# A change to a kernel

A Trainium2 kernel in Tile. Each change is traced through the code before it is run; then its result is given, and at the end why.

## The inputs

From the reference program:

~~~python
D_MODEL = 2048
BATCH = 1
SEQ = 256
DEPTH = 1
DEC_BATCH = 8
DEC_SEQ = 4
PAST_LEN = 2048
PAGE_SIZE = 128
LRU_WIDTH = D_MODEL // 2
LRU_BLOCKS = 8
LRU_BS = LRU_WIDTH // LRU_BLOCKS
LRU_C = 8.0
CONV_W = 4
GLA_HEADS = 4
GLA_DK = D_MODEL // 4 // GLA_HEADS
GLA_DV = D_MODEL // 2 // GLA_HEADS
GLA_RANK = 16
GLA_TAU = 16.0
GLA_CHUNK = 64
MLSTM_HEADS = 4
MLSTM_WIDTH = D_MODEL // 2
MLSTM_DH = MLSTM_WIDTH // MLSTM_HEADS
MLSTM_QKV_BS = 4
MLSTM_NB = MLSTM_WIDTH // MLSTM_QKV_BS
MLSTM_CHUNK = 64
D_FF = 4 * D_MODEL
N_BRANCH = 3
EPS = 1e-6
SPLIT_SIZES = (LRU_WIDTH, GLA_HEADS * GLA_DK, GLA_HEADS * GLA_DK, GLA_HEADS * GLA_DV, GLA_RANK,
               GLA_HEADS * GLA_DV, MLSTM_WIDTH, MLSTM_WIDTH, 2 * MLSTM_HEADS, N_BRANCH * D_MODEL)
D_IN = (LRU_WIDTH + 2 * GLA_HEADS * GLA_DK + 2 * GLA_HEADS * GLA_DV + GLA_RANK
        + 2 * MLSTM_WIDTH + 2 * MLSTM_HEADS + N_BRANCH * D_MODEL)
kernel_name = 'hybrid_rglru_gla_mlstm_decoder_step'
~~~

The reference program's inputs, by name, type and shape:

~~~text
x_prompt: float32 [1, 256, 2048]
x_sample: float32 [8, 4, 2048]
c_prompt: float32 [1, 2048]
c_sample: float32 [8, 2048]
state_lru_h: float32 [1, 8, 1024]
state_lru_conv: float32 [1, 8, 3, 1024]
state_gla: float32 [1, 8, 4, 128, 256]
state_mlstm_C: float32 [1, 8, 4, 256, 256]
state_mlstm_n: float32 [1, 8, 4, 256]
state_mlstm_m: float32 [1, 8, 4]
state_mlstm_conv: float32 [1, 8, 3, 1024]
w_ada: float32 [1, 2048, 12288]
b_ada: float32 [1, 12288]
g_norm1: float32 [1, 2048]
g_norm2: float32 [1, 2048]
w_in: float32 [1, 2048, 12312]
lru_conv_w: float32 [1, 4, 1024]
lru_conv_b: float32 [1, 1024]
lru_w_a: float32 [1, 8, 128, 128]
lru_b_a: float32 [1, 1024]
lru_w_x: float32 [1, 8, 128, 128]
lru_b_x: float32 [1, 1024]
lru_lam: float32 [1, 1024]
gla_w_g2: float32 [1, 16, 512]
gla_b_g: float32 [1, 512]
gla_g_norm: float32 [1, 256]
ml_conv_w: float32 [1, 4, 1024]
ml_conv_b: float32 [1, 1024]
ml_w_q: float32 [1, 256, 4, 4]
ml_w_k: float32 [1, 256, 4, 4]
ml_w_v: float32 [1, 256, 4, 4]
ml_b_if: float32 [1, 8]
ml_g_norm: float32 [1, 256]
w_br_lru: float32 [1, 1024, 2048]
w_br_gla: float32 [1, 1024, 2048]
w_br_ml: float32 [1, 1024, 2048]
w_out: float32 [1, 2048, 2048]
w_ff1: float32 [1, 2048, 8192]
w_ff2: float32 [1, 8192, 2048]
g_final: float32 [2048]
~~~

## The kernel

This version passes the check below. Parts that the changes do not touch are left out, as marked.

~~~python
import math
from contextlib import ExitStack, nullcontext
import concourse.bass as bass
import concourse.tile as tile
from concourse import mybir
from concourse._compat import with_exitstack
F32 = mybir.dt.float32
F32R = mybir.dt.float32r
AF = mybir.ActivationFunctionType
ALU = mybir.AluOpType
AX = mybir.AxisListType
P = 128
D = 2048
KT = D // P
NP = 256
NB = 8
TS = 4
NS = NB * TS
N = NP + NS
EPS = 1e-6
BIG = 3.4028235e38
SH1, SC1, GT1, SH2, SC2, GT2 = range(6)
NPRE = 3
CONSTS = [("ident", 128), ("eye", 32), ("bcol", 8), ("smask", 32), ("slo", 32),
          ("glo", 128), ("causal", 128), ("bdm", 128), ("hsel", 4), ("head", 4), ("half", 2)]
PARAMS = [("lcw", 32), ("lcb", 8), ("mcw", 32), ("mcb", 8), ("ba", 8), ("bx", 8), ("lam", 8),
# ... lines 27 to 29 left out
def _offsets(spec):
    off, at = {}, 0
    for n, w in spec:
        off[n] = (at, w)
        at += w
    return off, at
COFF, CW = _offsets(CONSTS)
POFF, PW = _offsets(PARAMS)
B_LRU, B_Q, B_GATE, B_MX, B_MO, B_MG = 0, 2, 6, 8, 10, 12
@with_exitstack
def trunk(ctx, tc, io):
    nc = tc.nc
    PSUM = bass.MemoryType.PSUM
    V, S, G, T, Q = nc.vector, nc.scalar, nc.gpsimd, nc.tensor, nc.sync
    cp = ctx.enter_context(tc.tile_pool(name="cp", bufs=1))
    big = ctx.enter_context(tc.tile_pool(name="big", bufs=1))
    wp = ctx.enter_context(tc.tile_pool(name="wp", bufs=3))
    sp = ctx.enter_context(tc.tile_pool(name="sp", bufs=2))
    pm = ctx.enter_context(tc.tile_pool(name="pm", bufs=4, space=PSUM))
    px = ctx.enter_context(tc.tile_pool(name="px", bufs=2, space=PSUM))
    pi = ctx.enter_context(tc.tile_pool(name="pi", bufs=1, space=PSUM))
    pa = ctx.enter_context(tc.tile_pool(name="pa", bufs=1, space=PSUM))
    ring = ctx.enter_context(tc.tile_pool(name="ring", bufs=1))
    ctx.enter_context(tc.manual_schedule(engines={mybir.EngineType.SP}))
    uid = [0]
    def nm(s):
        uid[0] += 1
        return f"{s}_{uid[0]}"
    def slot(i, dt=F32):
        return big.tile([P, 8, N], dt, tag=f"s{i}", name=nm(f"s{i}"))
    def flat(t):
        return t.rearrange("p a n -> p (a n)")
    def misc():
        return px.tile([P, 512], F32, tag="px", name=nm("px"))
    def longp():
        return pi.tile([P, 512], F32, tag="pi", name=nm("pi"))
    def sc(shape, tag, bufs=2):
        return sp.tile(shape, F32, tag=tag, name=nm(tag), bufs=bufs)
    con = cp.tile([P, CW], F32, tag="con", name="con")
    par = cp.tile([P, PW], F32, tag="par", name="par")
    G.dma_start(par, io["par"])
    def C(n):
        a, w = COFF[n]
        return con[:, a:a + w]
    def Pm(n):
        a, w = POFF[n]
        return par[:, a:a + w]
    ident, eye = C("ident"), C("eye")
    ones = cp.tile([P, P], F32, tag="ones", name="ones")
    V.memset(ones, 1.0)
    eps = cp.tile([P, 1], F32, tag="eps", name="eps")
    V.memset(eps, EPS)
    def row(n):
        return sp.tile([P, N], F32, tag=f"r_{n}", name=nm("row"), bufs=1)
    def t288(dt=F32):
        return sp.tile([P, N], dt, tag="t288", name=nm("t288"), bufs=5)
    def resets(t, val, one, step):
        G.memset(t, one)
        G.memset(t[:, 0:NP:step], val)
        G.memset(t[:, NP:N:TS], val)
        return t
    def head_bcast(p, r, w=N):
        def f(h):
            T.matmul(p[:, 0:w], ident[:, 32 * h:32 * h + 1].to_broadcast([P, P]), r[:, 0:w], start=True, stop=True)
        return f
    at = {"raw": (None,), "hi": (None,), "lo": (None,), "n": 0}
    bufs = {"raw": 3, "hi": 3, "lo": 3}
    def weight_tile(kind):
        i = at[kind][at["n"] % len(at[kind])]
        dt = F32 if kind == "raw" else F32R
        if i is None:
            return wp.tile([P, 1024], dt, tag=kind, name=nm(kind), bufs=bufs[kind])
        if i == "st":
            return sp.tile([P, 1028], dt, tag="st", name=nm("st"), bufs=2)[:, 0:1024]
        return flat(slot(i, dt))[:, 0:1024]
    def weight_tiles():
        at["n"] += 1
        return [weight_tile(n) for n in ("raw", "hi", "lo")]
    def stream(w, blk, act, kt, evac, g0=0, width=512, ahead=True, k0=0, kg=2, behind=None):
        nm_t = width // P
        pss = [pm.tile([P, 512], F32, tag="mm", name=nm("mm")) for _ in range(nm_t)]
        for g in range(k0 // kg, kt // kg):
            with tc.high_priority() if ahead else nullcontext():
                raw, hi, lo = (t.rearrange("p (k m) -> p k m", k=kg) for t in weight_tiles())
                Q.dma_start(raw, w[blk, g0 + g].rearrange("p (k m) -> p k m", k=kg))
                pace["hi"] = S.activation(hi, raw, AF.Copy)
                with tc.issue_after(behind.ins) if behind and g == 0 else nullcontext():
                    pace["lo"] = V.tensor_tensor(out=lo, in0=raw, in1=hi.bitcast(F32), op=ALU.subtract)
            def part(m, kk, i):
                k = kg * g + kk
                ps, ms = pss[m][:, :N], slice(m * P, (m + 1) * P)
                xh, xl = act(k)
                w, x = ((hi, xh), (hi, xl), (lo, xh))[i]
                pace["last"] = T.matmul(ps, w[:, kk, ms], x, start=k == k0 and i == 0, stop=k == kt - 1 and i == 2)
            if behind and g == 0:
                for i in range(3):
                    for kk in range(kg):
                        for m in range(nm_t):
                            with tc.issue_after(pace["last"].ins) if pace["last"] else nullcontext():
                                part(m, kk, i)
                yield
                continue
            for m in range(nm_t):
                for kk in range(kg):
                    for i in range(3):
                        part(m, kk, i)
                if g == kt // kg - 1:
                    with tc.high_priority():
                        evac(m, pss[m][:, :N])
            yield
    pace = {"every": (), "n": 0, "last": None}
    def every(p, skip=0):
        pace.update(every=p.split(), n=-skip)
    def run(gen):
        for _ in gen:
            if pace["every"]:
                if pace["n"] >= 0:
                    step(pace["every"][pace["n"] % len(pace["every"])])
                pace["n"] += 1
            for g in list(side):
                with tc.high_priority(), ExitStack() as behind:
                    for e in ("last", "lo", "hi", "prod"):
                        behind.enter_context(tc.issue_after(pace[e].ins))
                    if next(g, side) is side:
                        side.remove(g)
    side = []
    def beside(g):
        side.append(g)
        return g
    def finish(g):
        while g in side:
            if next(g, side) is side:
                side.remove(g)
    ct, th9 = (t288()[:, 0:KT * 9].rearrange("p (k c) -> p k c", k=KT) for _ in range(2))
    Q.dma_start(ct, io["ct"])
    S.activation(th9, ct, AF.Tanh, scale=0.5)
    V.scalar_tensor_tensor(th9, th9, 1.0, ct, ALU.add, ALU.mult)
    silc = cp.tile([P, KT * 9 + 23], F32, tag="silc", name="silc")
    V.memset(silc[:, KT * 9:], 0.0)
    V.tensor_scalar(silc[:, 0:KT * 9].rearrange("p (k c) -> p k c", k=KT), th9, 0.5, None, ALU.mult)
    mod = cp.tile([P, 6, KT, 9], F32, tag="mod", name="mod")
    modf = mod.rearrange("p j k c -> p (j k c)")
    bada = Pm("bada").rearrange("p (j k) -> p j k", j=6)
    def by_feature(ps, h, n):
        t = t288()[:, 0:n]
        V.transpose(t, ps[:, 256 * h:256 * h + n])
        return t.rearrange("p (m c) -> p m c", c=32)
    slots = {"ids": (None,), "n": 1, "queue": Q}
    halves_of = {}
    def raw_tile():
        i = slots["ids"][slots["n"] % len(slots["ids"])]
        slots["n"] += 1
        if i is None:
            return [ring.tile([P, 2048], F32, tag="ag", name=nm("ag"))]
        if i in ("xh", "xl"):
            if i not in halves_of:
                halves_of[i] = flat(big.tile([P, KT, N], F32, tag=i, name=nm(i)))[:, 0:4096].rearrange("p (i m) -> p i m", i=2), [0, 1]
# ... lines 187 to 189 left out
        if i == "st":
            return [sp.tile([P, 1028], F32, tag="st", name=nm("st"), bufs=2)[:, 0:1024] for _ in range(2)]
        return [flat(slot(i))[:, 0:2048]]
    def cond_product(name, load, each, cols, stat, finish):
        acc_ = []
        def products(raw, q):
            if not acc_:
                acc_.append(pa.tile([P, 512], F32, tag="pa", name=nm("pa")))
            ps = acc_[0]
            for i in range(each):
                k = each * q + i
                n = each // len(raw)
                views = [raw[i // n][:, cols * (i % n):cols * (i % n) + cols]] if n else raw
                w = cols // len(views)
                for h, v in enumerate(views):
                    v = v.rearrange("p (m j f) -> p j m f", j=4, f=32)
                    for j in range(4):
                        pace["prod"] = T.matmul(ps[32 * j:32 * j + 32, h * w // 4:(h + 1) * w // 4], stat(k), v[:, j],
                                                start=k == 0 and h == 0, stop=k == KT - 1, skip_group_check=True)
        def end():
            hs = range(-(-cols // 1024))
            with tc.high_priority():
                pvs = [by_feature(acc_[0], h, min(256, cols // 4 - 256 * h)) for h in hs]
            for h in hs:
                with tc.high_priority():
                    finish(h, pvs[h])
        n = KT // each
        for q in range(n):
            def ld(q=q):
                raw = raw_tile()
                load(raw, q)
                return raw
            yield name, ld, lambda raw, q=q: products(raw, q), end if q == n - 1 else None
    def ada_finish(kind, n=8):
        def finish(h, pv):
            r = slice(n * h, n * h + n)
            o = mod[:, kind, r, :]
            V.tensor_tensor(out=o, in0=pv[:, :, 0:9], in1=bada[:, kind, r].unsqueeze(2).to_broadcast([P, n, 9]), op=ALU.add)
            if kind in (SC1, SC2):
                gg = Pm("g1" if kind == SC1 else "g2")
                V.scalar_tensor_tensor(o, o, 1.0, gg[:, r].unsqueeze(2).to_broadcast([P, n, 9]), ALU.add, ALU.mult)
        return finish
    wada = {k: io["wada"][i] for i, k in enumerate((SH1, GT1, SH2, SC2, GT2))}
    def silu_c(k):
        return silc[:, 9 * k:9 * k + 32]
    def ada(kind):
        def load(raw, k):
            if len(raw) == 2:
                for h in range(2):
                    slots["queue"].dma_start(raw[h], wada[kind][h, k])
            else:
                slots["queue"].dma_start(raw[0].rearrange("p (h m) -> p h m", h=2), wada[kind][:, k].rearrange("h p m -> p h m"))
        return cond_product(kind, load, 1, 2048, silu_c, ada_finish(kind))
    def ada_half(name, kind, h):
        def load(raw, q):
            for i, r in enumerate(raw):
                n = 2 // len(raw)
                a = 2 * q + n * i
                slots["queue"].dma_start(r.rearrange("p (k m) -> p k m", k=n), wada[kind][h, a:a + n].rearrange("k p m -> p k m"))
        return cond_product(name, load, 2, 1024, silu_c, lambda _, pv: ada_finish(kind)(h, pv))
    def ada_quarter(name, h):
        def load(raw, q):
            n = 2048 // len(raw)
            for i, r in enumerate(raw):
                Q.dma_start(r, io["wsc"][h, q, :, n * i:n * i + n])
        return cond_product(name, load, 4, 512, silu_c, lambda _, pv: ada_finish(SC1, 4)(h, pv))
    def shift_product(dst, nb):
        def load(raw, k):
            slots["queue"].dma_start(raw[0][:, 0:512 * nb].rearrange("p (b m) -> p b m", b=nb),
                        io["win"][B_Q:B_Q + nb, k // 2, :, 512 * (k % 2):512 * (k % 2) + 512].rearrange("b p m -> p b m"))
        def add(h, o):
            n = o.shape[1]
            while h and shifts[0] in side:
                yield
            for m in range(n):
                d = dst[h][:, m, 0:NP]
                V.tensor_scalar(d, d, o[:, m, 0:1], None, ALU.add)
                yield
            d = smp(dst[h])[:, 0:n]
            G.tensor_tensor(out=d, in0=d, in1=o[:, :, 1:9].unsqueeze(3).to_broadcast([P, n, NB, TS]), op=ALU.add)
        def end(h, pv):
            o = sc([P, 8, 9], "cor")[:, 0:pv.shape[1]]
            V.tensor_copy(o, pv[:, :, 0:9])
            shifts.append(beside(add(h, o)))
        return cond_product("cor", load, 1, 512 * nb, lambda k: modf[:, (SH1 * KT + k) * 9:(SH1 * KT + k) * 9 + 32], end)
    done = set()
    held = []
    shifts = []
    def units():
        for h in range(4):
            yield from ada_quarter(f"sc{h}", h)
        yield from ada_half("sh0", SH1, 0)
        yield from ada_half("sh1", SH1, 1)
        yield from shift_product((qk, vv), NPRE)
        for k in (GT1, SH2, SC2, GT2):
            yield from ada(k)
    left = units()
    also = {}
    def load_one():
        u = next(left, None)
        if u:
            held.append((u[0], u[1](), u[2], u[3]))
    def visit(n=99):
        for _ in range(min(n, len(held))):
            name, raw, products, end = held.pop(0)
            products(raw)
            if end:
                end()
                done.add(name)
    def step(cs):
        for c in cs:
            if c == "L":
                load_one()
            elif c in "VF":
                with tc.high_priority(), tc.issue_after(pace["last"].ins):
                    visit(4 if c == "F" else 99)
            elif c in also:
                also[c]()
    def drain(n):
        while n not in done:
            if not held:
                load_one()
            visit()
    def sumsq(ps, x, k, s):
        if k == 0:
            S.activation(s, x, AF.Square)
            return
        sq = t288()
        pace["sq"] = S.activation(sq, x, AF.Square)
        if k < KT - 3:
            G.tensor_tensor(out=s, in0=s, in1=sq, op=ALU.add)
            sq = s
        elif k == KT - 3:
            pair.append(sq)
        elif k == KT - 2:
            V.tensor_tensor(out=sq, in0=sq, in1=pair.pop(), op=ALU.add)
        if k in (KT - 4, KT - 2, KT - 1):
            pace["sum"] = T.matmul(ps[:, :N], ones, sq, start=k == KT - 4, stop=k == KT - 1)
    pair = []
    def sumsq_last(ps, x, k, s):
        sq = s if k == 0 else t288()
        pace["sq"] = S.activation(sq, x, AF.Square)
        if 0 < k < KT - 4:
            G.tensor_tensor(out=s, in0=s, in1=sq, op=ALU.add)
        else:
            pair.append(sq)
        if k == KT - 1:
            with tc.issue_after(pace["last"].ins):
                for i, q in enumerate(pair):
                    T.matmul(ps[:, :N], ones, q, start=i == 0, stop=i == 4)
    def inv_sqrt(r, src, **ka):
        with tc.high_priority():
            t = t288()
            V.transpose(t, src)
            c = sc([P, N // 32], "rsc", 1)
            S.activation(c, t[:, 0:N:32], AF.Sqrt, **ka)
            V.reciprocal(c, c)
            V.transpose(r.rearrange("p (a b) -> p a b", b=32), c.unsqueeze(2).to_broadcast([P, N // 32, 32]))
        return r
    def rstd_of(ps):
        return inv_sqrt(row("lf"), ps[:, :N], bias=eps, scale=1.0 / D)
    def smp(a):
        return a[..., NP:N].rearrange("p k (b t) -> p k b t", b=NB)
    def split(dst_h, dst_l, src):
        n = src.shape[1]
        step = 2 if len(src.shape) == 3 else n
        for a in range(0, n, step):
            r = slice(a, min(a + step, n))
            S.activation(dst_h[:, r], src[:, r], AF.Copy)
            V.tensor_tensor(out=dst_l[:, r], in0=src[:, r], in1=dst_h[:, r].bitcast(F32), op=ALU.subtract)
    def halves(a, b):
        return lambda k: a[:, k, :] if k < 8 else b[:, k - 8, :]
# ... lines 362 to 365 left out
    xh = big.tile([P, KT, N], F32R, tag="xh", name="xh1")
    xl = big.tile([P, KT, N], F32R, tag="xl", name="xl1")
    ps = longp()
    def act1(k):
        return xh[:, k, :], xl[:, k, :]
    win = io["win"]
    def to_slot(dst, base):
        def f(m, p):
            S.copy(dst[:, base + m, :], p)
        return f
    slots.update(ids=(2, 3, 4, 5, 6, 7, None, "st"), n=0)
    for u in range(4):
        load_one()
    for u in range(4):
        sq = t288()
        S.activation(sq, xin(u), AF.Square)
        with tc.issue_after(pace["prod"].ins) if u else nullcontext():
            pace["sum"] = T.matmul(ps[:, :N], ones, sq, start=u == 0, stop=False)
        with tc.issue_after(pace["sum"].ins):
            visit(1)
    qk, vv = slot(8), slot(9)
    def pair_of(k):
        t = (xa, xb)[k // 8]
        return t[:, k % 8:k % 8 + 2, :], slice(k, k + 2)
    def samples(x, r, kind, op):
        xs, h = x[:, :, NP:N], xh[:, r, NP:N]
        V.tensor_tensor(out=smp(x), in0=smp(x), in1=mod[:, kind, r, 1:9].unsqueeze(3).to_broadcast([P, 2, NB, TS]), op=op)
        V.tensor_copy(h, xs)
        return V.tensor_tensor(out=xl[:, r, NP:N], in0=xs, in1=h.bitcast(F32), op=ALU.subtract)
    def scale(k, order=None):
        def then(i):
            if order is not None:
                order[i.ins.engine] = i
            return i
        def now(e):
            return tc.issue_after(order[e].ins) if order and e in order else nullcontext()
        x, r = pair_of(k)
        A, W = mybir.EngineType.Activation, mybir.EngineType.DVE
        with now(W):
            then(samples(x, r, SC1, ALU.mult))
        for i in range(2):
            f = mod[:, SC1, k + i, 0:1]
            with now(A):
                then(S.activation(xh[:, k + i, 0:NP], x[:, i, 0:NP], AF.Copy, scale=f))
            with now(W):
                l = then(V.scalar_tensor_tensor(xl[:, k + i, 0:NP], x[:, i, 0:NP], f, xh[:, k + i, 0:NP].bitcast(F32), ALU.mult, ALU.subtract))
        return l
    def normalise(k):
        x, r = pair_of(k)
        for i in range(2):
            V.scalar_tensor_tensor(x[:, i, 0:NP], x[:, i, 0:NP], mod[:, SC1, k + i, 0:1], rs[:, 0:NP], ALU.mult, ALU.mult)
        V.tensor_tensor(out=x[:, :, NP:N], in0=x[:, :, NP:N], in1=rs[:, NP:N].unsqueeze(1).to_broadcast([P, 2, NS]), op=ALU.mult)
    def shift(k):
        x, r = pair_of(k)
        samples(x, r, SH1, ALU.add)
        for i in range(2):
            f = mod[:, SH1, k + i, 0:1]
            S.activation(xh[:, k + i, 0:NP], x[:, i, 0:NP], AF.Identity, bias=f)
            V.scalar_tensor_tensor(xl[:, k + i, 0:NP], x[:, i, 0:NP], f, xh[:, k + i, 0:NP].bitcast(F32), ALU.add, ALU.subtract)
    def add_slot(dst, base):
        def f(m, p):
            d = dst[:, base + m, :]
            V.tensor_tensor(out=d, in0=d, in1=p, op=ALU.add)
        return f
    def by_rstd(dst, base):
        d = dst[:, base:base + 4, :]
        V.tensor_tensor(out=d, in0=d, in1=rs.unsqueeze(1).to_broadcast([P, 4, N]), op=ALU.mult)
        yield
    def more_x():
        k = 4 * len(xs_) + 4
        xs_.append(Q.dma_start((xa, xb)[k // 8][:, k % 8:k % 8 + 4, :], io["x"][:, k:k + 4, :]))
    def norm_part():
        for k in range(2 * len(sums) + 4, 2 * len(sums) + 6):
            sq = ssq if k == 4 else t288()
            with tc.issue_after(pace["hi"].ins):
                S.activation(sq, xin(k), AF.Square)
            if k > 4:
                V.tensor_tensor(out=ssq, in0=ssq, in1=sq, op=ALU.add)
        sums.append(0)
    def next_scales():
        for h in range(1, 4):
            while f"sc{h}" not in done:
                yield
            for k in (4 * h, 4 * h + 2):
                scale(k)
                yield
# ... lines 452 to 475 left out
    ssq, rs = row("rr"), row("lf")
    also.update(X=more_x, N=norm_part)
# ... lines 478 to 493 left out
    slots.update(ids=(5, 3, 6, 7, None, 0), n=0, queue=G)
    for b in range(NPRE, 4):
        run(stream(win, B_Q + b, act1, KT, to_slot((qk, vv)[b // 2], 4 * (b % 2))))
    def conv_tile(x, y, w, b, m):
        S.activation(y[:, m, 0:NP], x[:, m, 0:NP], AF.Identity, bias=b[:, m:m + 1], scale=w[:, m, 3:4])
        for j in (2, 1, 0):
            s = 3 - j
            V.scalar_tensor_tensor(y[:, m, s:NP], x[:, m, 0:NP - s], w[:, m, j:j + 1], y[:, m, s:NP], ALU.mult, ALU.add)
    def conv(x, y, w, b, state, cout, scr, tiles=range(8)):
# ... lines 503 to 534 left out
        S.activation(e, e, AF.Exp, scale=-1.0)
        V.tensor_scalar(s, e, 2.0, None, ALU.add)
        V.reciprocal(s, s)
        V.tensor_tensor(out=s, in0=s, in1=e, op=ALU.mult)
        V.tensor_tensor(out=z, in0=s, in1=s, op=ALU.mult)
# ... lines 540 to 545 left out
        V.tensor_tensor(out=a_, in0=a_, in1=s, op=ALU.mult)
# ... lines 547 to 586 left out
        st = sc([P, 8, NB], "lh0", 1)
        V.tensor_tensor(out=st, in0=aa[:, :, NP:N:TS], in1=Pm("h0").rearrange("p (k b) -> p k b", k=8), op=ALU.mult)
        V.tensor_tensor(out=thi[:, :, NP:N:TS], in0=thi[:, :, NP:N:TS], in1=st, op=ALU.add)
# ... lines 590 to 607 left out
    hselr = cp.tile([P, 4], F32R, tag="hselr", name="hselr")
# ... lines 609 to 612 left out
    for b in range(2):
        run(stream(win, B_LRU + b, act1, KT, to_slot(lx, 4 * b)))
        if b == 0:
            lru_ = beside(lru())
            wn = sp.tile([P, 1028], F32, tag="st", name=nm("st"), bufs=2)[:, 0:512].rearrange("p (k c) -> p k c", k=KT)
# ... lines 618 to 622 left out
    sm = cp.tile([P, N], F32, tag="sm", name="sm")
# ... lines 624 to 632 left out
    def gate_silu(base):
        def f(m, p):
            th = t288()
            S.activation(th, p, AF.Tanh, scale=0.5)
            V.scalar_tensor_tensor(sg[:, base + m, :], th, 1.0, p, ALU.add, ALU.mult)
        return f
    every("L L L L V . . .")
    slots.update(ids=(6, 7, "st", None), n=0)
    run(stream(win, B_GATE, act1, KT, gate_silu(0)))
    run(stream(win, B_GATE + 1, act1, KT, gate_silu(4)))
    def softlog(dst, p, bias, tmp):
        S.activation(tmp, p, AF.Abs, bias=bias)
        V.tensor_scalar(dst, p, bias, 0.0, ALU.add, ALU.min)
    def by_sequence(qm, q):
        G.memset(qm, 0.0)
        G.tensor_copy(qm.rearrange("p n (b j) -> p n b j", b=NB)[:, :, :, 0:TS], q)
    def quarters(t):
        t = t.rearrange("p (h j i) -> p h j i", h=4, j=4)
        G.tensor_copy(t, ident.rearrange("p (h i) -> p h i", h=4).unsqueeze(2).to_broadcast([P, 4, 4, NS]))
        return t.rearrange("p h j i -> p h (j i)")
    def by_head(dst, src):
        dst = dst.rearrange("p (h i) -> p h i", h=4)
        V.tensor_tensor(out=dst, in0=src.unsqueeze(1).to_broadcast([P, 4, NS]), in1=C("head").unsqueeze(2).to_broadcast([P, 4, NS]), op=ALU.mult)
        return dst
    def parts(dst, src, rep, los):
        n, w = dst.shape[1:]
        p = misc()[:, 0:n * w].rearrange("p (h e) -> p h e", h=n)
        for h in range(n):
            for i in range(2):
                T.matmul(p[:, h], rep[:, h], src[i], start=i == 0, stop=i == 1)
        S.copy(dst, p)
        for a, b in los:
            V.tensor_tensor(out=dst[a:b], in0=p[a:b], in1=dst[a:b].bitcast(F32), op=ALU.subtract)
    def rounded(dst, src):
        S.activation(dst[0], src, AF.Copy)
        V.tensor_tensor(out=dst[1], in0=src, in1=dst[0].bitcast(F32), op=ALU.subtract)
        return dst
    K_LO, V_LO = ((32, 64), (96, 128)), ((64, 128),)
    def spread(vx, v, half):
        for b in range(4 * half, 4 * half + 4):
            S.activation(vx[:, b], v.bitcast(F32), AF.Copy, scale=C("bcol")[:, b:b + 1])
    def steps(at):
        for s in range(max(at) + 1):
            for f in at.get(s, ()):
                f()
            yield
    def squares(dst, o):
        t = t288(), t288()
        for e in range(2):
            S.activation(t[e], o[:, e], AF.Square)
        V.tensor_tensor(out=dst, in0=t[0], in1=t[1], op=ALU.add)
    def head_sums(sq):
        p = misc()
        for h in range(4):
            T.matmul(p[32 * h:32 * h + 32, :N], ones[:, 0:32], sq[h], start=True, stop=True)
        return p[:, :N]
    def row_parts(t, r):
        S.activation(t[:, 0], r, AF.Copy)
        V.tensor_tensor(out=t[:, 1], in0=r, in1=t[:, 0].bitcast(F32), op=ALU.subtract)
        return t[:, 0], t[:, 1]
    def scaled_rows(y, z, r, h):
        p = misc()
        for i in range(2):
            T.matmul(p[:, :N], hselr[:, h:h + 1].to_broadcast([P, P]), r[i], start=i == 0, stop=i == 1)
        a = slice(2 * h, 2 * h + 2)
        V.tensor_tensor(out=z[:, a], in0=z[:, a], in1=p[:, :N].unsqueeze(1).to_broadcast([P, 2, N]), op=ALU.mult)
        split(y[0][:, a], y[1][:, a], z[:, a])
    def gather_tokens(dst, h, o):
        p = misc()
        v = o[:, 0:256].rearrange("p (e j f) -> p j e f", e=2, j=4)
        for j in range(4):
            T.matmul(p[32 * j:32 * j + 32, 0:64].rearrange("p (e f) -> p e f", e=2), eye, v[:, j], start=True, stop=True)
        V.transpose(dst[:, 2 * h:2 * h + 2, NP:N], p[:, 0:64].rearrange("p (e f) -> p e f", e=2))
    def gla():
# ... lines 707 to 722 left out
        V.tensor_tensor(out=g_cs[:, 0:4], in0=g_cs[:, 0:4], in1=ee[:, 0:4], op=ALU.subtract)
# ... lines 724 to 729 left out
        TAU = 1.0 / 16
# ... lines 731 to 733 left out
        V.tensor_tensor(out=dp, in0=csp[:, :, :, 63:64].to_broadcast([P, 4, 4, 64]), in1=csp, op=ALU.subtract)
        css, ds_ = smp(cs), smp(d_)
        V.tensor_tensor(out=ds_, in0=css[:, :, :, 3:4].to_broadcast([P, 4, NB, TS]), in1=css, op=ALU.subtract)
# ... lines 737 to 744 left out
        S.activation(d_, d_, AF.Exp, scale=TAU)
        kd = kk_[:, 0:4, :]
        V.tensor_tensor(out=kd, in0=ke, in1=d_, op=ALU.mult)
        yield
        V.tensor_tensor(out=ke, in0=ke, in1=ee[:, 4:8], op=ALU.mult)
# ... lines 750 to 771 left out
        V.tensor_tensor(out=asb, in0=p[:, P:P + NS], in1=C("slo"), op=ALU.max)
# ... lines 773 to 802 left out
        for h in range(5):
            if h < 4:
                st = sp.tile([P, 1028], F32, tag="st", name=nm("st"), bufs=2)[:, 0:1024].rearrange("p (c e) -> p c e", c=4)
# ... lines 806 to 837 left out
        sq = [bb[:, h * N:h * N + N] for h in range(4)]
        rs, rhl = bb[:, 4 * N:5 * N], []
# ... lines 840 to 842 left out
        tiles, vxs, pos = {}, {}, {}
        def first():
            parts(kp, k2, rep, K_LO)
            parts(vp[:, 0:2], v2, rep, V_LO)
        def second():
            parts(vp[:, 2:4], v2, rep[:, 2:4], V_LO)
        def load(n):
            tiles[n] = sp.tile([P, 1028], F32, tag="st", name=nm("st"), bufs=2)
            G.dma_start(tiles[n][:, 0:1024], io["gla"][n])
        def values(h, half):
            if half == 0:
                vxs[h] = flat(slot((4, 8)[h % 2], F32R))[:, 0:2048].rearrange("p (b e) -> p b e", b=NB)
            spread(vxs[h], vp[:, h], half)
        def tile_(n):
# ... lines 857 to 874 left out
            if q == 1:
                pos[h] = sc([P, 257], "os", 1)
                S.copy(pos[h][:, 0:256], po[:, 0:256])
        def head(h):
            squares(sq[h], oT[:, 2 * h:2 * h + 2])
            for e in range(2):
                o = oT[:, 2 * h + e, :]
                V.scalar_tensor_tensor(o, o, gn[:, e:e + 1], sg[:, 2 * h + e, :], ALU.mult, ALU.mult)
        def result(h):
            if h == 0:
                y.extend([slot(8, F32R), slot(3, F32R)])
            scaled_rows(y, oT, rhl, h)
        at = {}
        def do(s, f, *a):
            at.setdefault(s, []).append(lambda: f(*a))
# ... lines 890 to 895 left out
        def roots():
            inv_sqrt(rs, head_sums(sq), bias=eps, scale=1.0 / 256)
            rhl.extend(row_parts(slot(4, F32R), rs))
        for h in range(4):
            e = 6 * h + (9 if h < 3 else 7)
# ... lines 901 to 909 left out
            do(6 * h + 1, values, h, 1)
        do(27, roots)
        do(28, result, 0)
        do(28, result, 1)
        do(29, result, 2)
        do(29, result, 3)
        yield from steps(at)
        ygla.extend(y)
    visit()
    acc = (slot(6), slot(7))
    mrg, ygla, yml, gla_ = [], [], [], []
    def merge(br, y, w):
        for b in range(4):
            if br == 0 and b == 2:
                visit()
                slots.update(ids=(None,), n=0)
                every("L . V . . .", skip=5)
            if br == 0:
                gt = acc[b // 2][:, 4 * (b % 2):4 * (b % 2) + 4, :]
            elif br == 1:
                gt = ring.tile([P, 2048], F32, tag="ag", name=nm("ag"))[:, 0:4 * N].rearrange("p (k n) -> p k n", k=4)
            else:
                gt = slot(4)[:, 0:4, :]
            run(stream(win, B_MG + 4 * br + b, act1, KT, lambda m, p: S.activation(gt[:, m, :], p, AF.Tanh, scale=0.5)))
            if br == 0 and b == 0:
                for g in (*shifts, lru_):
                    finish(g)
                gla_.append(beside(gla()))
            if br == 1 and b == 0:
                finish(gla_[0])
                slots.update(ids=("st",), n=0)
                every("L . V . L . V" + 40 * " .")
            if br == 2 and b == 0:
                finish(ml_)
                mrg.extend([slot(0, F32R), slot(1, F32R), slot(2, F32R), slot(3, F32R)])
            def ev(m, p):
                k = 4 * b + m
                a = acc[k // 8][:, k % 8, :]
                if br == 0:
                    V.scalar_tensor_tensor(a, gt[:, m, :], 1.0, p, ALU.add, ALU.mult)
                    return
                t = t288()
                V.scalar_tensor_tensor(t, gt[:, m, :], 1.0, p, ALU.add, ALU.mult)
                (V if br == 1 else G).tensor_tensor(out=a, in0=a, in1=t, op=ALU.add)
                if br == 2:
                    h, l = mrg[k // 8][:, k % 8, :], mrg[2 + k // 8][:, k % 8, :]
                    S.activation(h, a, AF.Copy, scale=0.5)
                    V.scalar_tensor_tensor(l, a, 0.5, h.bitcast(F32), ALU.mult, ALU.subtract)
            run(stream(w, b, lambda k: (y[0][:, k, :], y[1][:, k, :]), 8, ev))
    slots.update(ids=(None, 7), n=0)
    every("L L V . . .")
    merge(0, ylru, io["wbl"])
    gates_ = {}
    def gates():
        lf, gc, ar, mr, rt = (row(n) for n in ("lf", "gc", "ar", "mr", "rt"))
        one, big_ = resets(row("rr"), 0.0, 1.0, NP), None
        def gate_rows(i):
            p = misc()
            sel = t288()[:, 0:P]
            G.tensor_copy(sel.rearrange("p (h m) -> p h m", h=4), eye[:, i:8:2].unsqueeze(2).to_broadcast([P, 4, 32]))
            T.matmul(p[:, :N], sel, sm, start=True, stop=True)
            return p
        pf = gate_rows(1)
        softlog(lf, pf[:, :N], Pm("bf"), rt)
        pI = gate_rows(0)
        V.tensor_scalar(ar, pI[:, :N], Pm("bi"), None, ALU.add)
        yield
        S.activation(rt, rt, AF.Exp, scale=-1.0)
        S.activation(rt, rt, AF.Ln, bias=1.0)
        yield
        V.tensor_tensor(out=lf, in0=lf, in1=rt, op=ALU.subtract)
        V.tensor_tensor_scan(gc, one, lf, 0.0, ALU.mult, ALU.add)
        yield
        V.tensor_tensor(out=ar, in0=ar, in1=gc, op=ALU.subtract)
        big_ = resets(row("lf"), -BIG, 0.0, NP)
        m0 = Pm("m0")
        V.tensor_copy(rt, ar)
        V.tensor_scalar(rt[:, 0:1], ar[:, 0:1], 0.0, None, ALU.max)
        V.tensor_tensor(out=rt[:, NP:N:TS], in0=ar[:, NP:N:TS], in1=m0, op=ALU.max)
# ... lines 989 to 991 left out
        V.tensor_tensor(out=gm, in0=gc, in1=mr, op=ALU.add)
# ... lines 993 to 998 left out
        S.activation(xr, gm, AF.Exp, scale=-1.0)
        V.tensor_scalar(rt[:, 0:NP], ar[:, 0:NP], mr[:, NP - 1:NP], None, ALU.subtract)
        def bt(a):
            return a.rearrange("p (b t) -> p b t", b=NB)
        mrs = bt(mr[:, NP:N])
        V.tensor_tensor(out=bt(rt[:, NP:N]), in0=bt(ar[:, NP:N]), in1=mrs[:, :, 3:4].to_broadcast([P, NB, TS]), op=ALU.subtract)
# ... lines 1005 to 1007 left out
        srow = sc([P, 3, NS], "srow", 1)
        V.tensor_tensor(out=bt(srow[:, 2, :]), in0=m0.unsqueeze(2).to_broadcast([P, NB, TS]), in1=mrs, op=ALU.subtract)
        S.activation(srow[:, 2, :], srow[:, 2, :], AF.Exp)
        V.tensor_copy(srow[:, 0, :], ar[:, NP:N])
        V.tensor_copy(srow[:, 1, :], wr[:, NP:N])
        csr = sc([P, NB], "csr", 1)
        V.tensor_copy(csr, srow[:, 2, 3:NS:TS])
        V.tensor_tensor(out=srow, in0=srow, in1=eye.unsqueeze(1).to_broadcast([P, 3, NS]), op=ALU.mult)
        scol = sc([P, 3], "scol", 1)
        V.tensor_reduce(out=scol, in_=srow, axis=AX.X, op=ALU.add)
        csm = sc([P, 4, NB], "csm", 1)
        V.tensor_tensor(out=csm, in0=csr.unsqueeze(1).to_broadcast([P, 4, NB]), in1=C("hsel").unsqueeze(2).to_broadcast([P, 4, NB]), op=ALU.mult)
        yield
        p = misc()
# ... lines 1022 to 1030 left out
        gates_.update(mr=mr, xr=xr, scol=scol, csb=csb, col=col)
# ... lines 1032 to 1038 left out
    def mlstm():
# ... lines 1040 to 1042 left out
        def bd(dst, w, scale):
            ws = sc([P, 8, 4], "bdw", 1)
            V.tensor_scalar(ws, w.rearrange("p (n d) -> p n d", n=8), scale, None, ALU.mult)
            for n in range(8):
                G.tensor_tensor(out=dst[:, n * P:(n + 1) * P].rearrange("p (g d) -> p g d", g=32),
                                in0=ws[:, n, :].unsqueeze(1).to_broadcast([P, 32, 4]), in1=bdm, op=ALU.mult)
# ... lines 1049 to 1053 left out
        V.tensor_tensor(out=w4, in0=Pm("wk4").rearrange("p (n c d) -> p n c d", n=8, c=4),
                        in1=Pm("wq").rearrange("p (n d) -> p n d", n=8).unsqueeze(2).to_broadcast([P, 8, 4, 4]), op=ALU.mult)
        V.tensor_reduce(out=wqk, in_=w4, axis=AX.X, op=ALU.add)
# ... lines 1057 to 1119 left out
        S.activation(psb, psb, AF.Exp, scale=-1.0)
        V.tensor_tensor(out=psb, in0=psb, in1=C("smask"), op=ALU.mult)
# ... lines 1122 to 1135 left out
        V.tensor_tensor(out=qt.rearrange("p (h i) -> p h i", h=4), in0=p[:, 0:256].rearrange("p (h i) -> p h i", h=4),
                        in1=cib.unsqueeze(2).to_broadcast([P, 4, 2 * NS]), op=ALU.mult)
        V.transpose(e0[:, 2048:2304], qt)
        V.tensor_tensor(out=psb, in0=psb, in1=pc[:, 0:NS], op=ALU.mult)
# ... lines 1140 to 1144 left out
        for h in range(4):
# ... lines 1146 to 1162 left out
            if h % 2 == 0:
                cst = sp.tile([P, 1028], F32, tag="st", name=nm("st"), bufs=2)
# ... lines 1165 to 1194 left out
        V.tensor_tensor(out=vn, in0=C("head").unsqueeze(2).to_broadcast([P, 4, NB]), in1=C("bcol").unsqueeze(1).to_broadcast([P, 4, NB]), op=ALU.mult)
# ... lines 1196 to 1202 left out
        sq = [row(n) for n in ("ar", "mr", "rt", "rr")]
        rs = []
        tiles, vxs, pos = {}, {}, {}
        yield
        def part(dst, src, i, los):
            parts(dst[:, 2 * i:2 * i + 2], src, rep[:, 2 * i:2 * i + 2], los)
        def ends():
            p = misc()
            for d in range(2):
                T.matmul(p[:, 32 * d:32 * d + 32], ks[:, d * P:(d + 1) * P], vn.rearrange("p h b -> p (h b)"), start=True, stop=True)
            V.tensor_copy(pnb, p[:, 0:64].rearrange("p (d h b) -> p h d b", d=2, h=4))
        def load(n):
            i = n % 4
            tiles[n] = sp.tile([P, 1028], F32, tag="st", name=nm("st"), bufs=2) if i < 2 else s9[:, 1028 * (i - 2):1028 * (i - 1)]
            G.dma_start(tiles[n], io["mC"][n])
        def values(h, half):
            if half == 0:
                vxs[h] = flat(slot((2, 4)[h % 2], F32R))[:, 0:2048].rearrange("p (b e) -> p b e", b=NB)
            spread(vxs[h], vp[:, h], half)
        def inter(n):
# ... lines 1223 to 1236 left out
            if q == 3:
                pos[h] = sc([P, 257], "os", 1)
                S.copy(pos[h], po[:, 0:257])
        def update(n):
            h, q = n // 4, n % 4
            s4 = tiles[n].rearrange("p (b d e) -> p b d e", b=2, d=2)
            for i in range(2):
                b = 2 * q + i
                pu = misc().rearrange("p (d e) -> p d e", d=2)
                for d in range(2):
                    T.matmul(pu[:, d], kp[:, h, d * P:(d + 1) * P], vxs[h][:, b, :], start=True, stop=True)
                for d in range(2):
                    s = s4[:, i, d, 0:256]
                    V.scalar_tensor_tensor(s, s, csb[:, h, b:b + 1], pu[:, d], ALU.mult, ALU.add)
                s = s4[:, i, :, 256]
                V.scalar_tensor_tensor(s, s, csb[:, h, b:b + 1], pnb[:, h, :, b], ALU.mult, ALU.add)
        def store(n):
            S.dma_start(io["o_C_s"][n], tiles[n])
        def gather(h):
            gather_tokens(nT, h, pos[h])
            p = misc()
            r = slice(32 * h, 32 * h + 32)
            T.matmul(p[r, 0:NS], pos[h][:, 256:257].to_broadcast([P, NS]), eye, start=True, stop=True)
            V.tensor_copy(den[r, NP:N], p[r, 0:NS])
        def head(h):
            squares(sq[h], nT[:, 2 * h:2 * h + 2])
            for e in range(2):
                o = nT[:, 2 * h + e, :]
                V.tensor_scalar(o, o, mn[:, e:e + 1], None, ALU.mult)
        at = {}
        def do(s, f, *a):
            at.setdefault(s, []).append(lambda: f(*a))
        def pair(k):
            return 5 + 3 * k
# ... lines 1271 to 1281 left out
        for k in range(8):
# ... lines 1283 to 1285 left out
            for i in range(2):
                n = 2 * k + i
                do(s + i, update, n)
                do(s + i + 1, store, n)
                do(s + i - 3, load, n)
# ... lines 1291 to 1293 left out
        def last():
            S.activation(den, den, AF.Abs)
            V.tensor_tensor(out=den, in0=den, in1=xr, op=ALU.max)
            V.scalar_tensor_tensor(den, den, EPS, den, ALU.mult, ALU.mult)
        def roots():
            r = row("gc")
            V.scalar_tensor_tensor(r, head_sums(sq), 1.0 / 256, den, ALU.mult, ALU.add)
            rs.extend(row_parts(slot(2, F32R), inv_sqrt(r, r)))
        do(e + 3, last)
        do(e + 4, roots)
# ... lines 1304 to 1308 left out
        for h in range(4):
            a = slice(2 * h, 2 * h + 2)
            V.scalar_tensor_tensor(nT[:, a], mo[:, a], 1.0, nT[:, a], ALU.add, ALU.mult)
            scaled_rows(y, nT, rs, h)
            yield
        yml.extend(y)
    mos = []
    ml_ = beside(mlstm())
    merge(1, ygla, io["wbg"])
    slots.update(ids=(None, 8), n=0, queue=Q)
    every("L L . V" + 12 * " .", skip=11)
    mo = slot(3)
    for b in range(2):
        def ev_mo(m, p, b=b):
            S.activation(mo[:, 4 * b + m, :], p, AF.Tanh, scale=0.5)
        run(stream(win, B_MO + b, act1, KT, ev_mo))
    mos.append(mo)
    visit()
    slots.update(ids=(None, "st", 5), n=0)
    every("L L L V . . .", skip=6)
    merge(2, yml, io["wbm"])
    visit()
    slots.update(ids=(None, "st", 8, 9, "xh", "xh", "xl", "xl", "xh", "xh", None, "st", 8, 9), n=0)
    every("L L L L L L . V ." + " L L ." * 4 + 20 * " .", skip=6)
    x2 = (slot(4), slot(5))
    for i in range(4):
        S.dma_start(x2[i // 2][:, 4 * (i % 2):4 * (i % 2) + 4, :], io["x"][:, 4 * i:4 * i + 4, :])
    pss = longp()
    ssum = row("gc")
    def act_m(k):
        return mrg[k // 8][:, k % 8, :], mrg[2 + k // 8][:, k % 8, :]
    def resid(x, z, kind, k):
        V.scalar_tensor_tensor(x[:, 0:NP], z[:, 0:NP], mod[:, kind, k, 0:1], x[:, 0:NP], ALU.mult, ALU.add)
        t = sc([P, NS], "rs_t", 2)
        bc = [P, NB, TS]
        V.tensor_tensor(out=t.rearrange("p (b t) -> p b t", b=NB), in0=z[:, NP:N].rearrange("p (b t) -> p b t", b=NB),
                        in1=mod[:, kind, k, 1:9].unsqueeze(2).to_broadcast(bc), op=ALU.mult)
        V.tensor_tensor(out=x[:, NP:N], in0=x[:, NP:N], in1=t, op=ALU.add)
    xf = (slot(6), slot(7))
    def scaled(b):
        x, f = (t[b // 2][:, 4 * (b % 2):4 * (b % 2) + 4, :] for t in (x2, xf))
        for i in range(4):
            G.tensor_scalar(f[:, i, 0:NP], x[:, i, 0:NP], mod[:, SC2, 4 * b + i, 0:1], None, ALU.mult)
        G.tensor_tensor(out=smp(f), in0=smp(x), in1=mod[:, SC2, 4 * b:4 * b + 4, 1:9].unsqueeze(3).to_broadcast([P, 4, NB, TS]), op=ALU.mult)
    for b in range(4):
        def ev_o(m, p, b=b):
            k = 4 * b + m
            x = x2[k // 8][:, k % 8, :]
            resid(x, p, GT1, k)
            if k == KT - 1:
                with tc.high_priority(), tc.issue_after(pace["last"].ins):
                    visit(4)
                with tc.issue_after(pace["prod"].ins):
                    sumsq(pss, x, k, ssum)
                with tc.high_priority(), tc.issue_after(pace["sum"].ins):
                    visit()
            else:
                sumsq(pss, x, k, ssum)
            if k == KT - 4:
                S.activation(sc([P, 1], "warm", 1), ssum[:, 0:1], AF.Sqrt)
        if b == 3:
            drain(SC2)
            for i in range(3):
                scaled(i)
        run(stream(io["wout"], b, act_m, KT, ev_o))
    every("")
    scaled(3)
    rs = rstd_of(pss)
    xh2 = big.tile([P, KT, N], F32R, tag="xh", name="xh2")
    xl2 = big.tile([P, KT, N], F32R, tag="xl", name="xl2")
    with tc.high_priority():
        for k in range(KT):
            f = row(("ar", "mr")[k % 2])
            E = V if k < 2 else G
            h, l, sh = xh2[:, k, :], xl2[:, k, :], mod[:, SH2, k, 0:1]
            V.tensor_tensor(out=f, in0=xf[k // 8][:, k % 8, :], in1=rs, op=ALU.mult)
            S.activation(h[:, 0:NP], f[:, 0:NP], AF.Identity, bias=sh)
            fs = f[:, NP:N].rearrange("p (b t) -> p b t", b=NB)
            E.tensor_tensor(out=fs, in0=fs, in1=mod[:, SH2, k, 1:9].unsqueeze(2).to_broadcast([P, NB, TS]), op=ALU.add)
            S.activation(h[:, NP:N], f[:, NP:N], AF.Copy)
            V.scalar_tensor_tensor(l[:, 0:NP], f[:, 0:NP], sh, h[:, 0:NP].bitcast(F32), ALU.add, ALU.subtract)
            E.tensor_tensor(out=l[:, NP:N], in0=f[:, NP:N], in1=h[:, NP:N].bitcast(F32), op=ALU.subtract)
    facc = (slot(6), slot(7))
    pss = None
    def ff1(hb):
        hh, hl = slot(hb % 2, F32R), slot(2 + hb % 2, F32R)
        for b in range(2):
            def ev(m, p, b=b):
                r = t288()
                S.activation(r, p, AF.Relu)
                G.tensor_tensor(out=r, in0=r, in1=r, op=ALU.mult)
                i = 4 * b + m
                split(hh[:, i, :], hl[:, i, :], r)
            run(stream(io["wf1"], 2 * hb + b, ahead=hb + b > 0, act=lambda k: (xh2[:, k, :], xl2[:, k, :]), kt=KT, evac=ev))
        return hh, hl
    def ff2(hb, h):
        for b in range(4):
            def ev(m, p, b=b):
                k = 4 * b + m
                a = facc[k // 8][:, k % 8, :]
                if hb == 0:
                    S.copy(a, p)
                    return
                x = x2[k // 8][:, k % 8, :]
                if hb < 7:
                    V.tensor_tensor(out=a, in0=a, in1=p, op=ALU.add)
                    if hb == 6:
                        resid(x, a, GT2, k)
                    return
                resid(x, p, GT2, k)
                sumsq_last(pss, x, k, ssum)
                if k < KT - 4:
                    S.activation(x, x, AF.Copy, scale=Pm("gf")[:, k:k + 1])
            run(stream(io["wf2"], b, lambda k: (h[0][:, k, :], h[1][:, k, :]), 8, ev, g0=4 * hb))
    h = ff1(0)
    at.update(raw=(None, None, 8))
    slots.update(ids=(9, None, "st"), n=0)
    every("L . . L . . L . . . . . V" + 7 * " .")
    for hb in range(8):
        hn = ff1(hb + 1) if hb < 7 else None
        if hb == 6:
            drain(GT2)
        if hb == 7:
            pss = longp()
            ssum = row("gc")
        ff2(hb, h)
        h = hn
    with tc.issue_after(pace["sq"].ins):
        for k in range(12, 14):
            x = x2[1][:, k - 8, :]
            S.activation(x, x, AF.Copy, scale=Pm("gf")[:, k:k + 1])
    rs = rstd_of(pss)
    for i, (a, b) in enumerate(((0, 1), (1, 3), (3, 6), (6, 8), (8, 11), (11, 14), (14, 16))):
        t = x2[a // 8][:, a % 8:(b - 1) % 8 + 1, :]
        with tc.high_priority():
            if b <= 14:
                V.tensor_tensor(out=t, in0=t, in1=rs.unsqueeze(1).to_broadcast([P, b - a, N]), op=ALU.mult)
            else:
                for k in range(a, b):
                    x = x2[1][:, k - 8, :]
                    V.scalar_tensor_tensor(x, x, Pm("gf")[:, k:k + 1], rs, ALU.mult, ALU.mult)
            (Q, S)[i % 2].dma_start(io["o_y"][:, a:b, :], t)
OUTS = {"o_y": (P, KT, N), "o_lh": (P, 8, 9), "o_lconv": (P, 8, 27), "o_mconv": (P, 8, 27), "o_gla_p": (P, 4, 256),
        "o_gla_s": (8, P, 1024), "o_C_p": (2, P, 1028), "o_C_s": (16, P, 1028), "o_m": (P, 9)}
def _consts():
    import numpy as np
    p = np.arange(P)
    f = np.float32
    c = {}
    i = np.arange(NS)
    c["bcol"] = (p[:, None] % 32) // TS == np.arange(NB)[None]
    sm = ((p[:, None] % 32) // TS == i[None] // TS) & (p[:, None] % TS <= i[None] % TS)
    c["smask"] = sm
    c["ident"] = p[:, None] == p[None]
    c["eye"] = p[:, None] % 32 == i[None]
    c["slo"] = np.where(sm, -BIG, 0.0)
# ... lines 1465 to 1472 left out
def kernel(**inputs):
    import numpy as np
    import concourse.bacc as _bacc
    from concourse.bass_utils import run_bass_kernel_spmd as _run
    I = {k: np.asarray(v) for k, v in inputs.items()}
    def pack(w, width=512):
        k, m = w.shape
        n = 1024 // width
        return np.ascontiguousarray(w.reshape(k // (n * P), n, P, m // width, width).transpose(3, 0, 2, 1, 4)).reshape(
            m // width, k // (n * P), P, 1024)
    def fm(v):
        v = v.reshape(v.shape[:-1] + (-1, P))
        return np.moveaxis(np.moveaxis(v, -1, 0), -1, 1)
    def flat(v):
        return v.reshape(v.shape[0], -1)
# ... lines 1488 to 1491 left out
    def rows(v):
        return np.repeat(np.moveaxis(v, -1, 0), 32, 0).reshape(P, -1)
    bif = I["ml_b_if"][0]
    p = {
        "lcw": fm(I["lru_conv_w"][0]), "lcb": fm(I["lru_conv_b"][0]), "mcw": fm(I["ml_conv_w"][0]), "mcb": fm(I["ml_conv_b"][0]),
        "ba": fm(I["lru_b_a"][0]), "bx": fm(I["lru_b_x"][0]), "lam": fm(I["lru_lam"][0]),
        "g1": fm(I["g_norm1"][0]), "g2": fm(I["g_norm2"][0]), "gf": fm(I["g_final"]), "bg": fm(I["gla_b_g"][0]),
        "gn": fm(I["gla_g_norm"][0]), "mn": fm(I["ml_g_norm"][0]), "bada": fm(I["b_ada"][0]),
        "h0": fm(I["state_lru_h"][0]),
# ... lines 1501 to 1508 left out
    arrays = {
        "lst": np.ascontiguousarray(flat(fm(I["state_lru_conv"][0]))), "mst": np.ascontiguousarray(flat(fm(I["state_mlstm_conv"][0]))),
        "wg2": np.tile(np.pad(I["gla_w_g2"][0], ((8, 8), (0, 0))), (4, 1)),
        "x": np.ascontiguousarray(fm(x)), "ct": np.ascontiguousarray(fm(c)), "par": np.ascontiguousarray(par), "con": _consts(),
        "wada": np.ascontiguousarray(I["w_ada"][0].reshape(KT, P, 6, 2, 1024)[:, :, [SH1, GT1, SH2, SC2, GT2]].transpose(2, 3, 0, 1, 4)),
        "wsc": np.ascontiguousarray(I["w_ada"][0].reshape(4, 4, P, 6, 4, 512)[:, :, :, SC1].transpose(3, 0, 2, 1, 4)).reshape(4, 4, P, 2048), "win": pack(win), "wsm": np.ascontiguousarray(wsm.reshape(KT, P, 32).transpose(1, 0, 2)).reshape(P, 512),
        "lruw": np.ascontiguousarray(np.concatenate([I["lru_w_a"][0], I["lru_w_x"][0]], 0).transpose(1, 0, 2)).reshape(P, 2048),
# ... lines 1516 to 1522 left out
    for n, a in arrays.items():
        io[n] = nc.dram_tensor(n, a.shape, F32, kind="ExternalInput").ap()
    for n, s in OUTS.items():
        io[n] = nc.dram_tensor(n, s, F32, kind="ExternalOutput").ap()
    with tile.TileContext(nc, schedule_with_timeline_sim=True) as tc:
        trunk(tc, io)
    r = _run(nc, [arrays], core_ids=[0]).results[0]
    y = r["o_y"].transpose(2, 1, 0).reshape(N, D)
    lh = r["o_lh"].transpose(2, 1, 0).reshape(9, 1024)
    def convs(o):
        o = o.transpose(2, 1, 0).reshape(27, 1024)
        return o[0:3].reshape(1, 1, 3, 1024), o[3:].reshape(1, NB, 3, 1024)
# ... lines 1535 to 1546 left out
~~~

## The check

Each version is built for the chip and then run in the instruction-level simulator with its race detector on. The run must end, and the outputs must be finite and agree with the reference within bounds. A version can fail by a data race, a semaphore race, a deadlock, NaN or inf, wrong values, a read of memory that it has not written, or a refusal by the build. The simulator fills memory that was never written with NaN and refuses most reads of bytes that still belong to an earlier tile. Tile gives a tile its slot at its first write; tiles of one tag take their slots in the order in which the code first writes them, while other ready work may be reordered; a deadlock over slots is found when the kernel is built.

## Change 1, to the kernel above

~~~diff
--- before.py
+++ after.py
@@ -290,6 +290,7 @@
         if u:
             held.append((u[0], u[1](), u[2], u[3]))
     def visit(n=99):
+        import os; os.write(2,("V %s\n"%[h[0] for h in held[:n]]).encode())
         for _ in range(min(n, len(held))):
             name, raw, products, end = held.pop(0)
             products(raw)
@@ -922,8 +923,7 @@
         for b in range(4):
             if br == 0 and b == 2:
                 visit()
-                slots.update(ids=(None,), n=0)
-                every("L . V . . .", skip=5)
+                every("")
             if br == 0:
                 gt = acc[b // 2][:, 4 * (b % 2):4 * (b % 2) + 4, :]
             elif br == 1:
@@ -937,8 +937,6 @@
                 gla_.append(beside(gla()))
             if br == 1 and b == 0:
                 finish(gla_[0])
-                slots.update(ids=("st",), n=0)
-                every("L . V . L . V" + 40 * " .")
             if br == 2 and b == 0:
                 finish(ml_)
                 mrg.extend([slot(0, F32R), slot(1, F32R), slot(2, F32R), slot(3, F32R)])
@@ -1328,8 +1326,8 @@
     every("L L L V . . .", skip=6)
     merge(2, yml, io["wbm"])
     visit()
-    slots.update(ids=(None, "st", 8, 9, "xh", "xh", "xl", "xl", "xh", "xh", None, "st", 8, 9), n=0)
-    every("L L L L L L . V ." + " L L ." * 4 + 20 * " .", skip=6)
+    slots.update(ids=(None, "st", "xh", "xh", "xl", "xl", 8, 9), n=0)
+    every("L L . L L . L L V" + " L L ." * 3 + " L L V" + " L L ." * 4 + 20 * " .", skip=3)
     x2 = (slot(4), slot(5))
     for i in range(4):
         S.dma_start(x2[i // 2][:, 4 * (i % 2):4 * (i % 2) + 4, :], io["x"][:, 4 * i:4 * i + 4, :])
@@ -1367,7 +1365,7 @@
             if k == KT - 4:
                 S.activation(sc([P, 1], "warm", 1), ssum[:, 0:1], AF.Sqrt)
         if b == 3:
-            drain(SC2)
+            import os; os.write(2,("XX held %s done %s\n"%([h[0] for h in held],sorted(map(str,done)))).encode()); drain(SC2)
             for i in range(3):
                 scaled(i)
         run(stream(io["wout"], b, act_m, KT, ev_o))
@@ -1427,26 +1425,21 @@
     for hb in range(8):
         hn = ff1(hb + 1) if hb < 7 else None
         if hb == 6:
-            drain(GT2)
+            os.write(2,("ZZ held %s done %s\n"%([h[0] for h in held],sorted(map(str,done)))).encode()); drain(GT2)
         if hb == 7:
             pss = longp()
             ssum = row("gc")
         ff2(hb, h)
         h = hn
     with tc.issue_after(pace["sq"].ins):
-        for k in range(12, 14):
+        for k in range(12, KT):
             x = x2[1][:, k - 8, :]
             S.activation(x, x, AF.Copy, scale=Pm("gf")[:, k:k + 1])
     rs = rstd_of(pss)
-    for i, (a, b) in enumerate(((0, 1), (1, 3), (3, 6), (6, 8), (8, 11), (11, 14), (14, 16))):
+    for i, (a, b) in enumerate(((0, 1), (1, 3), (3, 6), (6, 8), (8, 11), (11, 13), (13, 15), (15, 16))):
         t = x2[a // 8][:, a % 8:(b - 1) % 8 + 1, :]
         with tc.high_priority():
-            if b <= 14:
-                V.tensor_tensor(out=t, in0=t, in1=rs.unsqueeze(1).to_broadcast([P, b - a, N]), op=ALU.mult)
-            else:
-                for k in range(a, b):
-                    x = x2[1][:, k - 8, :]
-                    V.scalar_tensor_tensor(x, x, Pm("gf")[:, k:k + 1], rs, ALU.mult, ALU.mult)
+            V.tensor_tensor(out=t, in0=t, in1=rs.unsqueeze(1).to_broadcast([P, b - a, N]), op=ALU.mult)
             (Q, S)[i % 2].dma_start(io["o_y"][:, a:b, :], t)
 OUTS = {"o_y": (P, KT, N), "o_lh": (P, 8, 9), "o_lconv": (P, 8, 27), "o_mconv": (P, 8, 27), "o_gla_p": (P, 4, 256),
         "o_gla_s": (8, P, 1024), "o_C_p": (2, P, 1028), "o_C_s": (16, P, 1028), "o_m": (P, 9)}
~~~

### Trace

1. The hunks in order.
 - `visit` gains `import os; os.write(2, ...)`, which runs on the host only.
 - `merge(0)` at `b == 2`: the ring-only loads, `slots.update(ids=(None,), n=0)` and `every("L . V . . .", skip=5)`, become `every("")`. Tags touched: `ag`, and `s7` by what stays in `slots`.
 - `merge(1)` at `b == 0`: the `"st"` slots and their pacing go.
 - Before the `wout` streams: `ids` becomes eight entries (None, "st", xh, xh, xl, xl, 8, 9), with a new pace string and `skip=3`. Tags `ag`, `st`, `xh`, `xl`, `s8`, `s9`.
 - Before `drain(SC2)` and `drain(GT2)`: host prints.
 - Tail: the `gf` scaling covers k = 12..15. The output pieces become (11,13), (13,15), (15,16), all multiplied by `rs` alone.

2. Host prints. `import os` inside `visit` is local to `visit`. The one at `b == 3` binds `os` in `trunk`, and the later `os.write` at `hb == 6` runs after it. `held[:n]` with n = 99 is legal. They emit no instruction. Closed.

3. `every("")` in `merge(0)`. `"".split()` is an empty list and `if pace["every"]:` skips the step. Could a raw tile be left over in `s7`, where `acc[1]` is first written at `b == 2`? The `visit()` just above consumes everything held, and no load follows until `slots.update(ids=(None, 8), n=0, queue=Q)`. The ring tile `gt` of `merge(1)` meets no load either. Closed by that `visit()`.

4. Loads lost. Old `merge(0)` from `b == 2`: two rounds of 8 + 4 yields, with skip 5, gives tokens 0..18, so L at 0, 6, 12, 18. The two MX streams after it run tokens 19..34, two more L at 24 and 30. The old `merge(1)` string then gives 2. Eight loads move later. `units()` is a generator and `drain` loads whatever is missing, so no product is lost by this.

5. Pace in `wout`. Each `run(stream(io["wout"], b, act_m, KT, ev_o))` has 16 // 2 = 8 groups and 8 yields, so 32 in all. With `skip=3`, yield j runs token j − 3.
 The tokens are: L0 L1 .2 L3 L4 .5 L6 L7 V8; L9 L10 .11 L12 L13 .14 L15 L16 .17; L18 L19 V20; L21 L22 .23 L24 L25 .26 L27 L28 .29 and so on.
 Yields 0..2 do nothing. Yield 3 runs token 0. Yield 23, the last of b = 2, runs token 20, a V. Yields 24..31 run tokens 21..28.

6. Slots in those trips. Loads 0..5 take None, st, xh, xh, xl, xl; loads 6..11 take 8, 9, None, st, xh, xh. The V at token 8 visits loads 0..5, because L6 and L7 are the fifth and sixth L. Loads 12, 13 take xl, xl and the V at token 20 clears all. Every reuse up to there has a visit between. Lines 187 to 189, which choose the half, are left out; the passing version already takes `xh` for two pairs in one cycle.

7. The end of b = 3. Are all loads consumed before `xh2` and `xl2` take the tags? The consumer is in `ev_o` at `k == KT - 1`: `visit(4)`, then `visit()`. It is called by `evac(m, ...)` inside the last group, before that group's `yield`. `run` calls `step` only after the yield. So token 28, run at yield 31, comes after the last `visit()`.
 - Old string: skip 6 puts yield 31 at token 25, which is `.`; the last L were tokens 18 and 19. Nothing stayed held.
 - New string: token 28 is L. One load is made after the last visit and stays in `held`.

8. Which tile it is. It is the 20th load of the phase (6 + 6 + 2 + 6), index 19, and 19 % 8 = 3 gives `xh`. The next lines are `every("")`, `scaled(3)`, `rs = rstd_of(pss)` and `xh2 = big.tile([P, KT, N], F32R, tag="xh", name="xh2")`, then writes of `xh2`. Pool `big` has `bufs=1`. The raw `xh` tile still has a reader to come, the matmul in `products`.

9. When that reader comes. `h = ff1(0)` runs with `every("")` in force, so no visit. The next V is token 12 of `"L . . L . . L . . . . . V"`, during `ff1(1)`. The visit sits under `tc.issue_after(pace["last"].ins)`, and `pace["last"]` is then a matmul of `ff1(1)`, which reads `xh2`. So `xh2` waits for release of the raw tile, that waits for its product, the product must follow a matmul on TensorE, and that matmul needs `xh2`. That is a cycle on every schedule. `tc.issue_after` keeps the product behind that matmul in the order, so the scheduler cannot turn this around.

10. Could `drain(SC2)` shift the slot and avoid it? The loads before this phase lie partly in left-out lines, so the drain may make d loads one by one, visited at once. The last slot has index 19 + d.
 - d = 1 or 2 gives `xl`: the same cycle with `xl2`.
 - d = 3 gives 8, which `at.update(raw=(None, None, 8))` uses for weights. The second stream group that wants `s8` comes before V.
 - d = 4 gives 9, the first of `ids=(9, None, "st")`, loaded at token 0 while V is token 12. The load sits on the SP queue, which `manual_schedule` keeps in code order, ahead of weights the earlier matmuls need.
 - d = 5 gives the ring tile, wanted by token 3, with `bufs=1`.
 - d = 6 gives two of the two `st` buffers, wanted by token 6.
 - d = 7 is `xh` again.
 Every shift meets a reuse before the visit.

11. Could the generator be exhausted, so that token 28 loads nothing? `units()` gives 16 + 16 + 16 + 64 = 112 loads. Counted from the gate streams on: 8, then 8 in `merge(0)`, 2 with MO, 18 in `merge(2)`, 19 before token 28, together 55. Exhaustion needs 57 made before the gate streams, some of them in left-out lines. With 57 the passing version, which makes 16 + 8 + 2 + 18 + 14 = 58 from the gate streams to the end of `wout`, would have had none left for its `ff` pacing and `drain(GT2)`. That pacing points to loads remaining. This is the one gap, and a narrow one.

12. The tail. `sumsq_last` scales x by `gf` for k < 12, and the loop now covers 12..15 once each, after `pace["sq"]`, the last Square. The squares read x before the scaling, in code order on ScalarE, and Tile tracks the overwrite. Slices: (11,13) is 3:5, (13,15) is 5:7, (15,16) is 7:8, all in `x2[1]`. The arithmetic is x·gf·rs as before. Closed.

13. Weighing. The prints, the removed pacing and the tail are sound. The new pace string leaves one raw tile held past the last `visit()`, in a tag whose next owner is needed by the instructions ahead of its reader. The expected failure is a slot deadlock, found at the build, with `xh2` (or `xl2`, `s8`, `s9`, `ag`, `st`) waiting for a release that cannot come.

Verdict before the run: it deadlocks (chance of passing: 7 in 100).

### Result

The version deadlocked.

~~~text
DeadlockException: Deadlock detected!
Tile hi_1621_12088 (needed by I-12091, InstActivation from kernel.py::115) is waiting for a slot of tag 'hi' of pool 'wp' (bufs=3); all of that tag's slots are held by hi_1612_11998, hi_1615_12028, hi_1618_12058.
Tile raw_1629_12177 (needed by I-12180, InstDMACopy from kernel.py::114) is waiting for a slot of tag 'raw' of pool 'wp' (bufs=3); all of that tag's slots are held by raw_1620_12087, raw_1623_12117, raw_1626_12147.
Tile xh2_11875 (needed by I-11879, InstActivation from kernel.py::1383) is waiting for a slot of tag 'xh' of pool 'big' (bufs=1); all of that tag's slots are held by xh_1450_10844.
Tile row_1589_11891 (needed by I-11892, InstTensorTensor from kernel.py::1382) is waiting for a slot of tag 'r_ar' of pool 'sp' (bufs=1); all of that tag's slots are held by row_1587_11877.
Tile row_1590_11898 (needed by I-11899, InstTensorTensor from kernel.py::1382) is waiting for a slot of tag 'r_mr' of pool 'sp' (bufs=1); all of that tag's slots are held by row_1588_11884.
If the tiles on a line above must be live at the same time, raise bufs= for their tag or give some of them another tag.
  line 1520, in kernel: with tile.TileContext(nc, schedule_with_timeline_sim=True) as tc:
~~~

## Trying a fix

Steps 7 to 9 found it: `xh2_11875` waits for tag 'xh', held by `xh_1450_10844`, while the 'hi', 'raw' and `r_ar`/`r_mr` waits are the queue behind it. Token 28 must stop being a load; every load before it is still consumed in `ev_o`.

~~~diff
--- before.py
+++ after.py
@@ -1328,5 +1328,5 @@
     visit()
     slots.update(ids=(None, "st", "xh", "xh", "xl", "xl", 8, 9), n=0)
-    every("L L . L L . L L V" + " L L ." * 3 + " L L V" + " L L ." * 4 + 20 * " .", skip=3)
+    every("L L . L L . L L V" + " L L ." * 3 + " L L V" + " L L ." * 2 + " L" + 22 * " .", skip=3)
     x2 = (slot(4), slot(5))
     for i in range(4):
~~~

Tokens 21, 22, 24, 25 and 27 load five raw tiles by yield 30, and `visit(4)` plus `visit()` in the last group take all five; token 28 is now a dot, so `xh2` finds its tag released. Loads 14 to 18 take distinct tiles freed by token 20, if the drain adds none. The left-out lines choosing halves and the unseen count of earlier loads remain risks, including whether `GT1` is complete in time; a count from the `shifts` suggests it is. Chance of passing: 85 in 100.

The patched version passed the check.

The run confirms the patch for the check, though not on a chip. It cures the fault and gives up one early load, which later pacing makes. "Token 28 must stop being a load" is too strong: a `visit()` before `every("")`, or `skip=5`, would likely serve, untested. "every load before it is still consumed in `ev_o`" is false: the V tokens 8 and 20 consume the first fourteen. The forecast's `GT1` estimate rested on left-out lines.

## Why change 1 failed

The rule comes from the code and the message: a slot is freed only after its holder's last access, and here that access, the read in `products`, was ordered behind the slot's next owner. Before the change, `skip=6` put the last L of the `wout` streams at yield 25, token 19, and yield 31 fell on a dot, so the `visit()` at `k == KT - 1` emptied `held`.

On a chip. The build stops while the instructions are being ordered, so no program exists and nothing reaches a chip.

The trace in hindsight. The forecast was right. Steps 5 to 9 decided it, and their counts hold.

Step 12 is false in "`sumsq_last` scales x by `gf` for k < 12": that line stands in `ev` of `ff2`, under `if k < KT - 4`.

The failing run settles the doubts of steps 10 and 11: the holder is an `xh` tile, so the shift d was 0 or 7, or one that ends on `xh` again, and the generator was not exhausted. Steps 6 and 11 rested partly on left-out lines. The patched version passed with the removed pacing and the new tail in place, which agrees with the trace's finding that they are sound.

To carry over. When a pace string or skip around a queued prefetch changes, run it to the last yield and check that no load falls after the final visit if its slot's next owner feeds the instructions that the load's consumer is ordered behind.
